# A change to a kernel

A Trainium2 kernel in raw Bass. Each change is traced through the code before it is run; then its result is given, and at the end why.

## The inputs

From the reference program:

~~~python
D_MODEL = 1024
BATCH = 1
SEQ = 1024
DEPTH = 1
D_MIX = D_MODEL
D_HGRN = D_MIX // 2
D_CONV = D_MIX - D_HGRN
HGRN_HEAD_DIM = 128
HGRN_HEADS = D_HGRN // HGRN_HEAD_DIM
CHUNK = 64
CONV_WIDTH = 31
CONV_PAD = CONV_WIDTH // 2
N_IN = 5 * D_HGRN + 2 * D_CONV
PEER_HEADS = 8
PEER_KEYS = 128
PEER_EXPERTS = PEER_KEYS * PEER_KEYS
PEER_TOPK = 16
PEER_DKEY = 256
PEER_HALF = PEER_DKEY // 2
PEER_BLOCK = 128
EPS = 1e-6
kernel_name = 'hgrn2_conformer_peer_hybrid_encoder'
_drawn_inputs = setup_inputs
def setup_inputs(seed: int = 0) -> dict:
    key = jax.random.key(seed)
    ks = jax.random.split(key, 24)
    nrm = jax.random.normal
    f32 = jnp.float32
    Dm = D_MODEL
    return {
        'x': nrm(ks[0], (BATCH, SEQ, Dm), f32),
        'c': nrm(ks[1], (BATCH, Dm), f32),
        'ada_w': nrm(ks[2], (DEPTH, Dm, 6 * Dm), f32) * (0.5 * Dm ** -0.5),
        'ada_b': nrm(ks[3], (DEPTH, 6 * Dm), f32) * 0.02,
        'norm_mix_g': 1.0 + 0.05 * nrm(ks[4], (DEPTH, Dm), f32),
        'w_in': nrm(ks[5], (DEPTH, Dm, N_IN), f32) * Dm ** -0.5,
        'lb_gamma_fwd': 0.1 * nrm(ks[6], (DEPTH + 1, D_HGRN), f32),
        'lb_gamma_bwd': 0.1 * nrm(ks[7], (DEPTH + 1, D_HGRN), f32),
        'hgrn_norm_g': 1.0 + 0.05 * nrm(ks[8], (DEPTH, D_HGRN), f32),
        'conv_w': nrm(ks[9], (DEPTH, CONV_WIDTH, D_CONV), f32) * CONV_WIDTH ** -0.5,
        'conv_b': 0.02 * nrm(ks[10], (DEPTH, D_CONV), f32),
        'conv_ln_g': 1.0 + 0.05 * nrm(ks[11], (DEPTH, D_CONV), f32),
        'conv_ln_b': 0.02 * nrm(ks[12], (DEPTH, D_CONV), f32),
        'w_out': nrm(ks[13], (DEPTH, D_MIX, Dm), f32) * D_MIX ** -0.5,
        'norm_ffn_g': 1.0 + 0.05 * nrm(ks[14], (DEPTH, Dm), f32),
        'peer_wq': nrm(ks[15], (DEPTH, Dm, PEER_HEADS * PEER_DKEY), f32) * Dm ** -0.5,
        'peer_keys1': nrm(ks[16], (DEPTH, PEER_KEYS, PEER_HALF), f32) * PEER_HALF ** -0.5,
        'peer_keys2': nrm(ks[17], (DEPTH, PEER_KEYS, PEER_HALF), f32) * PEER_HALF ** -0.5,
        'peer_u': nrm(ks[18], (DEPTH, PEER_EXPERTS, Dm), f32) * Dm ** -0.5,
        'peer_v': nrm(ks[19], (DEPTH, PEER_EXPERTS, Dm), f32),
        'final_ada_w': nrm(ks[20], (Dm, 2 * Dm), f32) * (0.5 * Dm ** -0.5),
        'final_ada_b': 0.02 * nrm(ks[21], (2 * Dm,), f32),
        'final_norm_g': 1.0 + 0.05 * nrm(ks[22], (Dm,), f32),
    }
def setup_inputs(seed=0):
    import zlib
    import numpy as np
    out = dict(_drawn_inputs(seed))
    spreads = {}
    factors = {'norm_mix_g': 2.798,
     'lb_gamma_fwd': 8.0,
     'lb_gamma_bwd': 8.0,
     'hgrn_norm_g': 3.813,
     'conv_b': 16.163,
     'conv_ln_g': 11.946,
     'conv_ln_b': 29.683,
     'norm_ffn_g': 3.073}
    for name, (base, spread) in spreads.items():
        noise = np.random.default_rng([zlib.crc32(name.encode()), seed]).standard_normal(out[name].shape)
        drawn = base * np.exp(spread * noise) if base else spread * noise
        out[name] = __import__('jax').numpy.asarray(drawn.astype(out[name].dtype))
    for name, factor in factors.items():
        out[name] = (out[name] * factor).astype(out[name].dtype)
    return out
~~~

## The kernel

This version passes the check below. Parts that the changes do not touch are left out, as marked.

~~~python
from contextlib import ExitStack
import numpy as np
import concourse.bass as bass
from concourse import mybir
F32 = mybir.dt.float32
BF16 = mybir.dt.bfloat16
F32R = mybir.dt.float32r
U32 = mybir.dt.uint32
I32 = mybir.dt.int32
ALU = mybir.AluOpType
ACT = mybir.ActivationFunctionType
AX = mybir.AxisListType
P = 128
T = 1024
D = 1024
DC = D // P
HALF = 512
HEADS = 4
CHUNK = 64
# ... lines 20 to 29 left out
NT = len(TILES)
# ... lines 31 to 36 left out
PH = 8
KEYS = 128
TOPK = 16
NB = T // P
WT = 32
# ... lines 42 to 51 left out
KB = 1024
BASE = 16512
R0 = BASE
F0 = BASE + 128 * KB
# ... lines 56 to 67 left out
def step1(nc, m, io, sem):
    at = m.at
# ... lines 70 to 80 left out
    with ctx:
        m.hold = ExitStack()
        ps = m.ps = [m.hold.enter_context(nc.psum_tensor(f"s1_ps{v}", [P, T], F32)) for v in range(2)]
# ... lines 84 to 93 left out
        w_in, w_rounded = [sem(f"s1_w_in{s}") for s in range(2)], sem("s1_w_r")
# ... lines 95 to 175 left out
        def _(pe):
# ... lines 177 to 188 left out
            for n, ks in enumerate(ADA_PIECES):
                for v in range(2):
                    pe.wait_ge(ada_in[2 * n + v], 16)
                for k in ks:
                    for v in range(2):
                        for h in range(2):
                            part = 32 * (2 * v + h)
# ... lines 196 to 264 left out
        self.hi, self.lo = m.w_hi, m.w_lo
        self.arrived = [sem(f"{name}_arrived{s}") for s in range(2)]
        self.rounded, self.split, self.used = sem(f"{name}_rounded"), sem(f"{name}_split"), sem(f"{name}_used")
# ... lines 268 to 285 left out
def project(pe, out, w_hi, w_lo, x_hi, x_lo, ks=range(DC), halves=range(2), first=0, last=DC - 1):
# ... lines 287 to 305 left out
def scan_of(m, dve, d):
    low = m.head.low[d]
    b = low[:, :].rearrange("p (n c) -> p n c", c=CHUNK)
    mid, last = (CHUNK // 2 - 1, CHUNK - 1) if d == 0 else (CHUNK // 2, 0)
# ... lines 310 to 316 left out
def front(nc, m, io, sem):
    at, col = m.at, m.col
# ... lines 319 to 344 left out
    with ctx:
# ... lines 346 to 403 left out
        def _(sp):
            for n in range(2, NT):
# ... lines 406 to 411 left out
                src = io["w_in"][n + 2] if n + 2 < NT else io["w_out"][n + 2 - NT]
# ... lines 413 to 455 left out
        def _(pe):
            def project_part(n, ks):
# ... lines 458 to 465 left out
                hi, lo = m.first if n == 2 else (w.hi[n % 2], w.lo[n % 2])
# ... lines 467 to 472 left out
            def ada_rows(k):
# ... lines 474 to 479 left out
                for v in range(2):
                    for h in range(2):
                        part = 32 * (2 * v + h)
# ... lines 483 to 629 left out
        def _(act):
            def round_tile(n):
                w.round(act, n // 2, n % 2)
# ... lines 633 to 660 left out
            def value(h):
                n = tile_of("v", h)
                act.wait_ge(w.used, n + 3)
# ... lines 664 to 668 left out
            def keep_value():
                n = tile_of("v", 1)
                act.wait_ge(w.used, n + 3)
# ... lines 672 to 677 left out
            def gate(h):
                n = tile_of("g", h)
                act.wait_ge(w.used, n + 3)
# ... lines 681 to 692 left out
            def power(h, d):
                act.wait_ge(prep[d], h + 1)
                last = CHUNK - 1 if d == 0 else 0
# ... lines 696 to 796 left out
            act.wait_ge(w.used, tile_of("fb", 1) + 3)
# ... lines 798 to 851 left out
            act.wait_ge(w.used, NT + 2)
            for i, k in enumerate(FROM_DRAM):
                act.wait_ge(mix_in[i], 16)
                act.activation(m.hn_hi[:, :, k, :], two(raw[i][:, :]), ACT.Copy).then_inc(mix_hi, 1)
            square_of(3)
            act.wait_ge(second_in, 16)
            act.activation(m.second[0][:, :, :], next_w[0][:, :, :], ACT.Copy).then_inc(second_hi, 1)
            root_of(3)
            act.wait_ge(done, HEADS)
            act.activation(m.hn_hi[:, :, HEADS - 1, :], two(o[:, :]), ACT.Copy).then_inc(mix_hi, 1)
            act.wait_ge(stored, 16 * (HEADS - 1))
        @block.vector
        def _(dve):
# ... lines 865 to 872 left out
            def scale(h):
                dve.wait_ge(q_ready, h + 1)
                for d in range(2):
                    dve.wait_ge(ku_power[d], h + 1)
                    dve.tensor_tensor(ku[d][:, :], ku[d][:, :], kk[d][:, :], ALU.mult).then_inc(ku_ready[d], 1)
# ... lines 878 to 886 left out
            def gated(c):
# ... lines 888 to 890 left out
                src = abuf if c else ps[1]
                dve.tensor_tensor(hp[:, PAD:PAD + T], src[:, :], sig[:, :], ALU.mult).then_inc(glu_done, 1)
                dve.drain()
            def remainder(n):
                dve.wait_ge(w.rounded, n + 1)
                dve.tensor_tensor(w.lo[n % 2][:, :, :], w.raw[n % 2][:, :, :], w.hi[n % 2][:, :, :].bitcast(F32),
                                  ALU.subtract).then_inc(split_dve, 1)
# ... lines 898 to 952 left out
            for c in range(CONV_C):
                dve.tensor_tensor(acc[:, c, :], acc[:, c, :], r[:, :], ALU.mult).then_inc(xr, 1)
            dve.wait_ge(st_zero, 1)
            for h in range(HEADS):
# ... lines 957 to 967 left out
                for part in range(4):
                    if part == 2:
                        dve.tensor_tensor(st_both[:, :, :], st[0][:, :, :], st[1][:, :, :], ALU.add)
                    for odd in range(2):
                        dve.wait_ge(pm_ready[odd], 8 * h + 5 + part)
# ... lines 973 to 987 left out
                else:
                    for i, k in enumerate(FROM_DRAM):
                        if i % 2:
                            dve.wait_ge(mix_hi, i + 1)
                            dve.tensor_tensor(m.hn_lo[:, :, k, :], two(raw[i][:, :]), m.hn_hi[:, :, k, :].bitcast(F32),
                                              ALU.subtract).then_inc(lo_dve, 1)
# ... lines 994 to 1004 left out
            dve.tensor_tensor(m.hn_lo[:, :, HEADS - 1, :], two(o[:, :]), m.hn_hi[:, :, HEADS - 1, :].bitcast(F32),
                              ALU.subtract).then_inc(lo_dve, 1)
def step4(nc, m, io, sem):
    at = m.at
# ... lines 1009 to 1020 left out
    with ctx:
        ps = m.ps
        m.pu = m.hold.enter_context(nc.psum_tensor("s4_pu", [P, 2, HALF], F32))
# ... lines 1024 to 1026 left out
        w_in = [sem(f"s4_w_in{s}") for s in range(2)]
# ... lines 1028 to 1032 left out
        def parts(j):
            return (out_hi[j], out_lo[j]) if j < 5 else (m.w_hi[j - 5], m.w_lo[j - 5])
# ... lines 1035 to 1037 left out
        def _(sp):
            def load_w(j):
                if j >= 2:
                    sp.wait_ge(split, j - 1)
                src = io["w_out"][j + 3] if j < 5 else io["wq"][j - 5]
                sp.dma_start(raw(j)[:, :, :], src).then_inc(w_in[(j + 1) % 2], 16)
            load_w(1)
            for i, (k, h) in enumerate(ITEMS):
                sp.wait_ge(h1_ready, 1 if i < 2 else 2 if i < 4 else i - 1)
                sp.dma_start(x[:, i % 4, :], io["xT"][k][:, h * HALF:(h + 1) * HALF]).then_inc(x_in[i % 4], 16)
# ... lines 1048 to 1056 left out
        def _(act):
            def round_tile(j):
                if j:
                    act.wait_ge(w_in[(j + 1) % 2], 16 * ((j + 1) // 2))
                act.activation(parts(j)[0][:, :, :], raw(j)[:, :, :], ACT.Copy).then_inc(rounded, 1)
# ... lines 1062 to 1092 left out
        def _(pool):
            for j in range(7):
                pool.wait_ge(rounded, j + 1)
                hi, lo = parts(j)
                pool.tensor_tensor(lo[:, :, :], raw(j)[:, :, :], hi[:, :, :].bitcast(F32), ALU.subtract).then_inc(split, 1)
        @block.tensor
        def _(pe):
            def tile_half(i):
# ... lines 1101 to 1104 left out
                hi, lo = m.second if k == 2 else parts(k - 3)
                project(pe, ps[k % 2], hi, lo, m.hn_hi, m.hn_lo, halves=(h,)).then_inc(summed, 1)
# ... lines 1107 to 1124 left out
        def _(dve):
            def residual(i):
# ... lines 1127 to 1129 left out
                dve.scalar_tensor_tensor(h1[:, h, k, :], ps[k % 2][:, h * HALF:(h + 1) * HALF], m.mods[:, 2, k:k + 1],
                                         x[:, i % 4, :], ALU.mult, ALU.add).then_inc(h1_ready, 1)
# ... lines 1132 to 1139 left out
            def remainder(k):
                dve.wait_ge(y_hi, k + 1)
                dve.scalar_tensor_tensor(m.hn_lo[:, 0, k, :], y[:, k, :], m.mods[:, 3, k:k + 1],
                                         m.hn_hi[:, 0, k, :].bitcast(F32), ALU.add, ALU.subtract).then_inc(y_lo, 1)
            for k in range(2):
                dve.scalar_tensor_tensor(h1[:, :, k, :], two(ps[k][:, :]), m.mods[:, 2, k:k + 1], x[:, 2 * k:2 * k + 2, :],
                                         ALU.mult, ALU.add).then_inc(h1_ready, 1)
# ... lines 1147 to 1172 left out
        def buffer(name, shape, dt=F32):
# ... lines 1174 to 1184 left out
PICK_STEPS = 6
# ... lines 1186 to 1227 left out
RANKED = (0, 1, 2, 4, 5, 6, 3, 7)
MADE_PICKS = 2
QT = 2 * PH
DENSE = (4, 5, 6, 7)
RING = 8
SIDE = 2
SIDE_ROWS = 40
def wanted(m):
# ... lines 1236 to 1238 left out
    first = (SIDE_ROWS, 0, 0, 0)
    for rounds, blocks, skip in ((V_LEAD, 3, (0, 0, 0)), (P - SIDE_ROWS - V_LEAD, 4, (V_LEAD, V_LEAD, V_LEAD, 0))):
# ... lines 1241 to 1243 left out
        m -= rounds * blocks
    if m < 3 * SIDE_ROWS:
        i, b = divmod(m, 3)
# ... lines 1247 to 1254 stand in the diff
SIDE_AT, SIDE_TILES = 26, 74
def hot_tile(a, r):
    return HOT_AT[a] + r * HOT_TILES[a] // 16
def hot_batches(n):
    return [(a, r) for a in range(len(DENSE)) for r in range(16) if hot_tile(a, r) == n]
def rank_tile(i, x):
    if i < MADE_PICKS:
        return 4 - QT + x - 24
    return RANK_AT + (i - MADE_PICKS) * RANK_TILES + x * RANK_TILES // 32
def rank_steps(n):
    return [(i, x) for i in range(1, len(RANKED)) for x in range(24 if i < MADE_PICKS else 0, 32) if rank_tile(i, x) == n]
# ... lines 1266 to 1278 stand in the diff
    WG = 8
    slot = [at(f"s6_slot{s}", [P, D], F32, (R0, R0 + 32 * KB, F0 + 64 * KB)[s // 4] + 4 * KB * (s % 4)) for s in range(RING + SIDE)]
    hB = at("s6_hB", [P, SPARSE, D], F32, R0 + 80 * KB)
    sc = [at(f"s6_sc{s}", [P, 2 * PH, KEYS], F32, R0 + (96, 54)[s] * KB) for s in range(2)]
    eq = at("s6_eq", [P, TOPK, P], BF16, R0 + 48 * KB)
    diag = [at(f"s6_diag{s}", [P, P], F32, R0 + 52 * KB + 512 * s) for s in range(4)]
    q = [at(f"s5_q{s}", [P, HALF], F32, F0 + (32 + 2 * s) * KB) for s in range(2)]
    sc_made_here = at("s5_sc", [P, 2, SPARSE, KEYS], F32, F0 + 36 * KB)
    wb = [at(f"s6_wb{s}", [P, KEYS, WT], F32, F0 + 16 * KB * s) for s in range(2)]
    hot2 = [at(f"s6_hot2{s}", [P, 4, KEYS, 2], BF16, F0 + 32 * KB + 8 * KB * s) for s in range(2)]
    hotw = [[at(f"s6_hotw{s}{x}", [P, 4, KEYS, 2], BF16, F0 + (34 + 8 * s + 2 * x) * KB) for x in range(3)] for s in range(2)]
# ... lines 1290 to 1303 stand in the diff
    end = 0
    def small(name, shape, dt=F32):
        nonlocal end
        t = at(f"s6_{name}", shape, dt, end)
        end += -(-int(np.prod(shape[1:])) * (2 if dt == BF16 else 4) // 32) * 32
        return t
    end = R0 + 117 * KB + 512
    half = [small(f"half{s}", [P, P], U32) for s in range(2)]
    halff = [small(f"halff{s}", [P, P], BF16) for s in range(2)]
    pair = small("pair", [P, 2, P])
    assert end <= R0 + 120 * KB
    part = [at(f"s6_part{s}", [P, P], F32, F0 + 62 * KB + 512 * s) for s in range(4)]
# ... lines 1316 to 1331 left out
    with ctx:
        pu = m.pu
        pw = ctx.enter_context(nc.psum_tensor("s6_pw", [P, 2, HALF], F32))
        ph, py = m.ps
        landed = [sem(f"s6_landed{s}") for s in range(RING + SIDE)]
        taken, side_done = sem("s6_taken"), sem("s6_side_done")
        row_ready, ranked = sem("s6_row_ready"), sem("s6_ranked")
        sc_in, sc_used = [sem(f"s6_sc_in{s}") for s in range(2)], sem("s6_sc_used")
# ... lines 1340 to 1343 left out
        u_in = [sem(f"s6_u_in{s}") for s in range(UR)]
        hn_ready, u_done, gelu_done = sem("s6_hn_ready"), sem("s6_u_done"), sem("s6_gelu_done")
        xn_made = sem("s6_xn_made")
        g_stored = [sem(f"s6_g_stored{s}") for s in range(2)]
        w_stored = [sem(f"s6_w_stored{s}") for s in range(2)]
        sd_made, sd_taken, sd_stored = sem("s6_sd_made"), sem("s6_sd_taken"), [sem(f"s6_sd_stored{s}") for s in range(2)]
        hot_ready, hot1_ready, later_ready = sem("s6_hot_ready"), sem("s6_hot1_ready"), sem("s6_later_ready")
        pw_full = [sem(f"s6_pw_full{s}") for s in range(2)]
        pw_free = [sem(f"s6_pw_free{s}") for s in range(2)]
        v_in = [sem(f"s6_v_in{s}") for s in range(VR)]
# ... lines 1354 to 1359 stand in the diff
            [sem(f"s6_{n}{h}") for h in range(2)] for n in ("h2", "sqr", "ss", "root", "xn", "done", "st"))
        wq = Weights(m, sem, "s5w", raw_weights(m, "s5w", F0 + 40 * KB))
        q_ready, sc_made, sc_taken = (sem(f"s5_{n}") for n in ("qr", "scm", "sct"))
        sc_stored = [sem(f"s5_stored{s}") for s in range(2)]
        block = ctx.enter_context(nc.Block())
        w4 = m.w.rearrange("c p (k t) -> p c k t", t=WT)
        UNITS = 33
        def bank(c):
            return (pw[:, 0, :], pw[:, 1, :], pu[:, 0, :], pu[:, 1, :], py[:, 0:HALF], py[:, HALF:D],
                    ph[:, 0:HALF], ph[:, HALF:D])[c]
# ... lines 1370 to 1374 left out
        @block.sync
        def _(sp):
            for h in range(1, PH):
# ... lines 1378 to 1391 stand in the diff
                        if i == MADE_PICKS + 1:
                            for s in range(2):
                                sp.wait_ge(sd_stored[s], 16 * QT // 2)
                        elif i >= MADE_PICKS + 2:
                            sp.wait_ge(sc_used, i - MADE_PICKS - 1)
# ... lines 1397 to 1422 stand in the diff
                sp.dma_start(vt[n % VR][:, :, :], io["v_tiles"][V_TILES[VG * n] // VG]).then_inc(v_in[n % VR], 16)
# ... lines 1424 to 1446 stand in the diff
                for k in range(DC):
                    sp.wait_ge(done[h], k + 1)
                    sp.dma_start(io["out"][k][:, h * HALF:(h + 1) * HALF], y[:, h, k, :]).then_inc(stored[h], 16)
# ... lines 1450 to 1452 left out
        def _(pool):
            def gather(s, kind, b, j):
                pool.indirect_dma_start(out=slot[s][:, :], out_offset=None, in_=io[kind],
# ... lines 1456 to 1464 left out
            def fetch_side(j):
                if j >= SIDE:
                    pool.wait_ge(side_done, j - SIDE + 1)
# ... lines 1468 to 1483 left out
        def _(pe):
            def turn_h(b, out):
                t = slice(b * P, (b + 1) * P)
                for k in range(DC):
                    d = slice(k * P, (k + 1) * P)
                    pe.matmul(out[:, d], m.hn_hi[:, 0, k, t], m.turn[:, :], start=True, stop=False)
                    mm = pe.matmul(out[:, d], m.hn_lo[:, 0, k, t], m.turn[:, :], start=False, stop=True)
# ... lines 1491 to 1501 stand in the diff
                pe.wait_ge(gelu_done, i + 1)
                if i >= 2:
                    pe.wait_ge(sd_taken, i - 1)
                for b in range(NB - SPARSE):
                    c = slice(b * P, (b + 1) * P)
                    mm = pe.matmul(pw[:, i % 2, c], gst[i % 2][:, c], m.keysT[:, i % 2, :], start=True, stop=True)
                mm.then_inc(sd_made, 1)
            def open_unit(unit):
                if unit < 2:
                    pe.wait_ge(sd_taken, QT - 1 + unit)
                else:
                    pe.wait_ge(pw_free[unit % 2], unit // 2)
# ... lines 1514 to 1533 left out
            def add_side(j):
# ... lines 1535 to 1540 left out
                mm.then_inc(side_done, 1)
# ... lines 1542 to 1550 left out
            pe.sem_inc(wq.used, 2)
            for s in range(2):
                scores(0, s)
            for h in range(1, PH):
                for s in range(2):
                    wq.ready(pe, h, s)
                    pe.wait_ge(q_ready, h * 2 + s + 1)
                    project(pe, pu[:, s, :], wq.hi[s], wq.lo[s], m.hn_hi, m.hn_lo, halves=(0,)).then_inc(wq.used, 1)
# ... lines 1559 to 1563 left out
            pe.wait_ge(q_ready, 2 * PH + 2)
            turn_h(3, pu[:, :, :].rearrange("p a t -> p (a t)"))
            pe.wait_ge(sc_taken, 2 * PH + 2)
# ... lines 1567 to 1569 left out
            for n in range(-QT, KEYS):
# ... lines 1571 to 1573 left out
                for a in range(len(DENSE)):
# ... lines 1575 to 1578 left out
                for j in range(SIDE_ROWS):
                    if side_tile(j) == n:
                        add_side(j)
            for s in range(2):
# ... lines 1583 to 1588 stand in the diff
                        if c == 2:
                            pe.wait_ge(gelu_done, QT + KEYS)
                        elif c == 4:
                            pe.wait_ge(y_taken, 1)
                        elif c == 6:
                            pe.wait_ge(taken, number["u", SPARSE - 1, P - 1] + 1)
                    mm = pe.matmul(bank(c), vt[n // VG % VR][:, n % VG, c * P:(c + 1) * P], ct[:, n % CR, :],
# ... lines 1596 to 1598 left out
                if n < KEYS - 1:
                    mm.then_inc(v_done, 1)
            pe.drain().then_inc(v_done, 1)
# ... lines 1602 to 1621 left out
            squares(1, range(4, DC))
            pe.wait_ge(h2_ready[1], DC)
            squares(0, range(DC))
        @block.scalar
# ... lines 1626 to 1633 stand in the diff
                    return
                if n >= 2:
                    act.wait_ge(g_stored[n % 2], 16 * (n // 2))
                else:
                    act.wait_ge(sd_made, QT + n - 1)
                act.activation(gst[n % 2][:, :], pu[:, n % 2, :], ACT.Gelu).then_inc(gelu_done, 1)
                act.wait_ge(gelu_done, QT + n + 1)
                act.dma_start(m.g[n], gst[n % 2][:, :]).then_inc(g_stored[n % 2], 16)
            def dense_query(i):
                act.wait_ge(u_done, i + 1)
                if i >= 2:
                    act.wait_ge(sd_made, i - 1)
                act.activation(gst[i % 2][:, :], pu[:, i % 2, :], ACT.Copy).then_inc(gelu_done, 1)
# ... lines 1647 to 1660 left out
            def evacuate(a, r):
                n = 16 * a + r
                chunk = n // 4
                if n % 4 == 0 and chunk >= 2:
                    act.wait_ge(w_stored[chunk % 2], 16 * (chunk // 2))
                for h in range(2):
                    unit = UNITS * a + 1 + 2 * r + h
                    act.wait_ge(pw_full[unit % 2], unit // 2 + 1)
                    t = (n % 4) * 8 + 4 * h
# ... lines 1670 to 1676 stand in the diff
                       .then_inc(w_stored[chunk % 2], 16)
            def later_parts(a, r):
                n = 16 * a + r
                act.wait_ge(hot1_ready, n + 1)
                if n >= 2:
                    unit = UNITS * ((n - 2) // 16) + 2 + 2 * ((n - 2) % 16)
# ... lines 1683 to 1689 left out
            def gelu_rows(b):
                act.wait_ge(taken, number["u", b, P - 1] + 1)
                act.activation(dot[b][:, :], dot[b][:, :], ACT.Gelu).then_inc(gelu_dot, 1)
            def diagonal(j):
                if j == 0:
                    act.wait_ge(coef_ready, 1)
                if j >= 4:
                    act.wait_ge(side_done, j - 3)
                act.activation(diag[j % 4][:, :], m.ident[:, :], ACT.Copy, scale=dot[0][:, j:j + 1]).then_inc(diag_ready, 1)
            def take_y():
                act.wait_ge(side_done, SIDE_ROWS)
                act.activation(hB[:, 0, :], py[:, :], ACT.Copy).then_inc(y_taken, 1)
            def query(h, s):
                act.wait_ge(wq.used, h * 2 + s + 3)
                if h:
                    act.wait_ge(sc_made, h * 2 + s - 1)
                act.activation(q[s][:, :], pu[:, s, :], ACT.Copy).then_inc(q_ready, 1)
# ... lines 1707 to 1710 left out
            for h in range(PH):
# ... lines 1712 to 1718 left out
                act.activation(hn[:, h, :], hn[:, h, :], ACT.Identity, bias=m.mods[:, 3, h:h + 1]).then_inc(hn_ready, 1)
            for turned, b, src in ((1, 1, py[:, :]), (3, 3, pu[:, :, :].rearrange("p a t -> p (a t)")),
                                   (4, 2, pw[:, :, :].rearrange("p a t -> p (a t)"))):
                act.wait_ge(h_turned, turned)
                act.activation(hB[:, b, :], src, ACT.Copy).then_inc(h_kept, 1)
            softmax(0)
            for s in range(2):
                act.wait_ge(sc_stored[s], 16 * PH)
            done_rows = 0
            for n in range(-QT, KEYS):
# ... lines 1729 to 1745 left out
                for j in range(SIDE_ROWS):
                    if side_tile(j) == n + 1:
                        diagonal(j)
                if n == side_tile(SIDE_ROWS - 1) + 2:
                    take_y()
# ... lines 1751 to 1758 stand in the diff
                    act.activation(sq[h][:, k, :], y[:, h, k, :], ACT.Square).then_inc(sq_ready[h], 1)
            def take_turned(b):
                act.wait_ge(y_turned, b + 1)
                for h in range(2):
                    o = act.activation(y[:, 0, 4 * h:4 * h + 4, b * P:(b + 1) * P],
                                       (pw if h else pu)[:, b % 2, :].rearrange("p (k t) -> p k t", t=P), ACT.Copy)
# ... lines 1765 to 1783 left out
        def _(dve):
# ... lines 1785 to 1823 left out
            def ranked_key(i, s, step):
                shape = [P, TOPK, P // 2, 2]
# ... lines 1826 to 1850 left out
            def rows(i):
                dve.scalar_tensor_tensor(row[RANKED[i]][:, :], pair[:, 0, :], float(KEYS), pair[:, 1, :],
                                         ALU.mult, ALU.add).then_inc(row_ready, 1)
            def ranking(i, x):
                if x < 3 * PH:
                    if x == 0:
                        dve.wait_ge(sc_in[i % 2], 16 * ((i - MADE_PICKS) // 2 + 1))
                    pair, step = divmod(x, PICK_STEPS)
                    pick_step(dve, [(m.picks[i % MADE_PICKS], h, h % 2, sc[i % 2][:, 2 * h:2 * h + 2, :])
                                    for h in (2 * pair, 2 * pair + 1)], step)
                elif x == 24:
                    if i >= MADE_PICKS:
                        dve.drain().then_inc(sc_used, 1)
# ... lines 1864 to 1870 left out
            def take_picks(a):
# ... lines 1872 to 1879 left out
                dve.drain().then_inc(pw_free[unit % 2], 1)
# ... lines 1881 to 1886 left out
            def one_hots(a, r):
                n = 16 * a + r
                shape = [P, 4, KEYS, 2]
# ... lines 1890 to 1906 left out
            def sparse(i):
# ... lines 1908 to 1925 left out
                if b == 0 and j == SIDE_ROWS:
                    dve.wait_ge(y_taken, 1)
                dve.wait_ge(landed[i % RING], 16 * (i // RING + 1))
                if j == 0:
                    dve.tensor_scalar(y, s, dot[b][:, j:j + 1], None, ALU.mult).then_inc(taken, 1)
                else:
                    if j > (0 if b else SIDE_ROWS):
# ... lines 1933 to 1946 stand in the diff
                dve.wait_ge(w_in[i // WG % 2], 16 * (i // (2 * WG) + 1))
# ... lines 1948 to 1956 stand in the diff
                dve.tensor_copy(iota2[:, :, t], m.iota[:, :])
            dve.sem_inc(sc_taken, 2)
            dve.drain()
            for h in range(PH):
                for s in range(2):
# ... lines 1962 to 1966 left out
                    if not s:
                        dve.scalar_tensor_tensor(hn[:, h, :], m.h1_half[:, 1, h, :], m.mods[:, 4, h:h + 1], m.r[:, 1, :],
                                                 ALU.mult, ALU.mult).then_inc(xn_made, 1)
# ... lines 1970 to 1975 left out
            for n in range(-QT, KEYS):
# ... lines 1977 to 1985 left out
                            coefficients(0)
                for a in range(len(DENSE)):
                    if n == HOT_AT[a] - 1:
# ... lines 1989 to 2009 stand in the diff
            dve.wait_ge(sparse_in, 16)
            dve.wait_ge(y_out, SPARSE)
            for k in range(DC):
                residual(0, k)
            for h in (1, 0):
                dve.wait_ge(root[h], 1)
                for k in range(DC):
                    dve.scalar_tensor_tensor(y[:, h, k, :], y[:, h, k, :], m.mods[:, 7, k:k + 1], spread[h][:, :], ALU.mult,
                                             ALU.mult).then_inc(xn_ready[h], 1)
    m.hold.close()
STEPS = (step1, front, step4, step6)
def encoder_layer(nc, io, out, steps=4, scratch="Internal"):
    m = Mem()
    m.at = lambda name, shape, dt, off: nc.alloc_sbuf_tensor_at(name, shape, dt, offset=off)
    m.arena = nc.alloc_sbuf_tensor("arena", [P, (C0 + CB - BASE) // 4], F32)
    free = C0
    def constant(name, shape, dt=F32):
# ... lines 2027 to 2044 left out
    m.hn_hi = m.at("hn_hi", [P, 2, DC, HALF], F32R, R0)
    m.hn_lo = m.at("hn_lo", [P, 2, DC, HALF], F32R, R0 + 32 * KB)
    m.w_hi = [m.at(f"w_hi{s}", [P, DC, P], F32R, R0 + 64 * KB + s * 8 * KB) for s in range(2)]
    m.w_lo = [m.at(f"w_lo{s}", [P, DC, P], F32R, R0 + 68 * KB + s * 8 * KB) for s in range(2)]
    m.head = head_inputs(m)
    m.picks = [Picks(m, R0 + 104 * KB + 6144 * s, s) for s in range(MADE_PICKS)]
    m.y = m.at("y", [P, 2, DC, HALF], F32, R0 + 48 * KB)
    m.col = lambda name: m.cols[:, COL[name][0]:COL[name][1]]
    dram = lambda name, shape: nc.dram_tensor(name, shape, F32, kind=scratch).ap()
# ... lines 2054 to 2060 stand in the diff
        def sem(name):
            sems.append(nc.alloc_semaphore(name))
            return sems[-1]
        step(nc, m, io if n < 3 else {**io, "out": out}, sem)
        nc.clear_and_free_semaphores(sems)
        nc.all_engine_barrier()
def kernel(**inputs):
# ... lines 2068 to 2071 left out
    io = {k: nc.dram_tensor(f"in_{k}", v.shape, mybir.dt.from_np(v.dtype), kind="ExternalInput").ap()
# ... lines 2073 to 2078 left out
def layouts(inputs):
# ... lines 2080 to 2083 left out
    w = tiles(a["w_in"][0])
# ... lines 2085 to 2094 left out
    out = {
        "xT": a["x"][0].T.reshape(DC, P, T),
        "cols": cols,
        "ada": mods.reshape(DC, P, 8, D).transpose(2, 1, 0, 3),
        "w_in": w[order],
        "w_out": tiles(a["w_out"][0]),
        "wq": tiles(a["peer_wq"][0]),
        "keysT": np.stack([a["peer_keys1"][0].T, a["peer_keys2"][0].T], axis=1),
# ... lines 2103 to 2108 stand in the diff
~~~

## The check

Each version is built for the chip and then run in the instruction-level simulator with its race detector on. The run must end, and the outputs must be finite and agree with the reference within bounds. A version can fail by a data race, a semaphore race, a deadlock, NaN or inf, wrong values, a read of memory that it has not written, or a refusal by the build. The simulator fills memory that was never written with NaN and refuses most reads of bytes that still belong to an earlier tile.

## Change 1, to the kernel above

~~~diff
--- before.py
+++ after.py
@@ -1247,8 +1247,13 @@
         return "v", 1 + b, P - SIDE_ROWS + i - (V_LEAD if b == 2 else 0)
     return "v", 3, P - V_LEAD + m - 3 * SIDE_ROWS
 V_LEAD = 6
-KEPT = 8
-V_TILES = list(range(KEYS - KEPT, KEYS)) + list(range(KEYS - KEPT))
+KEPT_CT = 8
+KEPT = 12
+V_TILES = list(range(KEYS - 8, KEYS)) + list(range(KEYS - 12, KEYS - 8)) + list(range(KEYS - 16, KEYS - 12)) + list(range(KEYS - 16))
+KEPT_W = 2
+SPLIT_V = 120
+def in_parts(n):
+    return n < SPLIT_V and n % 4 == 3
 SPARSE_OPS = 2 * SPARSE * P - SIDE_ROWS
 RANK_AT, RANK_TILES = -9, 17
 HOT_AT, HOT_TILES = (28, 54, 79, 101), (20, 20, 18, 17)
@@ -1266,13 +1271,13 @@
 def sparse_by(n):
     tenths = 0
     for t in range(-QT, n + 1):
-        tenths += 42 if t < 2 else 33 if t < 30 else 35 if t < 93 else 43 if t < 118 else 39
+        tenths += 43 if t < 2 else 34 if t < 30 else 36 if t < 93 else 44 if t < 118 else 40
     return tenths // 10
 def side_tile(j):
     return SIDE_AT + j * SIDE_TILES // SIDE_ROWS
 def step6(nc, m, io, sem):
     at = m.at
-    UR = 4
+    UR = 2
     VG, VR = 4, 2
     CR = 8
     GR = 6
@@ -1290,14 +1295,19 @@
     hot1 = [at(f"s6_hot1{s}", [P, 4, KEYS, 2], BF16, F0 + (48, 60)[s] * KB) for s in range(2)]
     gst = [at(f"s6_gst{s}", [P, HALF], F32, F0 + 50 * KB + 2 * KB * s) for s in range(2)]
     sd = [at(f"s6_sd{s}", [P, NB - SPARSE, KEYS], F32, F0 + 32 * KB + 2 * KB * s) for s in range(2)]
-    ut = [at(f"s6_ut{s}", [P, DC, P], F32, R0 + 64 * KB + 4 * KB * s) for s in range(UR)]
+    ut = [at(f"s6_ut{s}", [P, 2, DC, P], F32, R0 + 64 * KB + 8 * KB * s) for s in range(UR)]
     hn = at("s6_hn", [P, DC, HALF], F32, R0 + 16 * KB)
     ct = at("s6_ct", [P, CR, HALF], F32, R0 + 48 * KB)
-    vt = [at(f"s6_vt{s}", [P, VG, D], F32, (F0, R0 + 64 * KB)[s]) for s in range(VR)]
+    vt = [at(f"s6_vt{s}", [P, VG, D], F32, (F0 + 56 * KB, R0 + 64 * KB)[s]) for s in range(VR)]
     gr = [at(f"s6_gr{s}", [P, 2, HALF], F32, (R0 + 96 * KB if s < 2 else R0 + 8 * KB) + 4 * KB * s) for s in range(GR)]
-    wr = [at(f"s6_wr{s}", [P, HALF // WT - 1, WG, WT], F32, (R0 + 104 * KB, F0 + 32 * KB)[s]) for s in range(2)]
+    wr = [at(f"s6_wr{s}", [P, HALF // WT - KEPT_W, WG, WT], F32, (R0 + 104 * KB, F0 + 32 * KB)[s]) for s in range(2)]
+    wb_kept = at("s6_wb_kept", [P, KEPT_W, KEYS, WT], F32, F0)
+    v_lo = [at(f"s6_v_lo{s}", [P, VG, D], F32R, (F0 + 56 * KB, R0 + 64 * KB)[s]) for s in range(VR)]
+    v_hi = at("s6_v_hi", [P, D], F32R, F0 + 46 * KB)
+    ct_lo = at("s6_ct_lo", [P, CR, HALF], F32R, R0 + 48 * KB)
+    ct_hi = [at(f"s6_ct_hi{s}", [P, HALF], F32R, F0 + (50 + 2 * s) * KB) for s in range(2)]
     y = m.y
-    h1_dense = [at(f"s6_h1_dense{i}", [P, n, HALF], F32, F0 + o * KB) for i, (n, o) in enumerate(((4, 64), (2, 60), (2, 48)))]
+    h1_dense = at("s6_h1_dense", [P, DC, HALF], F32, F0 + 56 * KB)
     h1_sparse = at("s6_h1_sparse", [P, DC, HALF], F32, R0 + 16 * KB)
     sq = [at(f"s6_sq{h}", [P, DC, HALF], F32, o) for h, o in ((0, R0 + 104 * KB), (1, F0 + 32 * KB))]
     spread = [at(f"s6_spread{h}", [P, HALF], F32, R0 + 32 * KB + 2 * KB * h) for h in range(2)]
@@ -1354,6 +1364,8 @@
         g_in = [sem(f"s6_g_in{s}") for s in range(GR)]
         w_in = [sem(f"s6_w_in{s}") for s in range(2)]
         product = sem("s6_product")
+        v_rounded, v_split = sem("s6_v_rounded"), sem("s6_v_split")
+        ct_rounded, ct_split = sem("s6_ct_rounded"), sem("s6_ct_split")
         v_done, made = sem("s6_v_done"), sem("s6_made")
         dense_in, sparse_in = sem("s6_dense_in"), sem("s6_sparse_in")
         h2_ready, sq_ready, ss_ready, root, xn_ready, done, stored = (
@@ -1378,14 +1390,16 @@
                 for s in range(2):
                     wq.load(sp, h, s, io["wq"][h * 2 + s])
             for n in range(-QT, KEYS):
-                i = n + QT
-                if i >= UR:
-                    sp.wait_ge(u_done, i - UR + 1)
-                else:
-                    sp.wait_ge(wq.used, 2 * PH + 1 + i // 2)
-                sp.dma_start(ut[n % UR][:, :, :], io["wq"][i] if n < 0 else io["u_tiles"][n]).then_inc(u_in[n % UR], 16)
+                pair = (n + QT) // 2
+                if n % 2 == 0:
+                    if pair >= UR:
+                        sp.wait_ge(u_done, 2 * (pair - UR + 1))
+                    else:
+                        sp.wait_ge(wq.used, 2 * PH + 1 + pair)
+                    src = io["wq"][n + QT:n + QT + 2].rearrange("a p k e -> p a k e") if n < 0 else io["u_tiles"][n // 2]
+                    sp.dma_start(ut[pair % UR][:, :, :, :], src).then_inc(u_in[pair % UR], 16)
                 for i in range(MADE_PICKS, len(RANKED)):
-                    if n == (UR - QT if i == MADE_PICKS else UR if i == MADE_PICKS + 1 else rank_tile(i - 2, 24) + UR):
+                    if n == (4 - QT if i == MADE_PICKS else 4 if i == MADE_PICKS + 1 else rank_tile(i - 2, 24) + 4):
                         if i == MADE_PICKS:
                             for s in range(2):
                                 sp.wait_ge(sc_stored[s], 16 * PH)
@@ -1397,26 +1411,29 @@
                         sp.dma_start(sc[i % 2][:, :, :], m.scores[RANKED[i]]).then_inc(sc_in[i % 2], 16)
             def load_w(g):
                 if g == 0:
-                    sp.wait_ge(w_stored[0], 16 * (HALF // WT) // 2)
-                    sp.wait_ge(w_stored[1], 16 * ((HALF // WT) // 2 - 1))
+                    for s in range(2):
+                        sp.wait_ge(w_stored[s], 16 * (HALF // WT - KEPT_W) // 2)
                     sp.wait_ge(ranked, len(DENSE))
                     sp.wait_ge(row_ready, SPARSE)
                 elif g >= 2:
                     sp.wait_ge(product, WG * (g - 1))
-                n = V_TILES[WG * g]
-                sp.dma_start(wr[g % 2][:, :, :, :], w4[:, 0:HALF // WT - 1, n:n + WG, :]).then_inc(w_in[g % 2], 16)
+                n = V_TILES[WG * g] // WG * WG
+                sp.dma_start(wr[g % 2][:, :, :, :], w4[:, :, n:n + WG, :]).then_inc(w_in[g % 2], 16)
             def load_g(p):
+                n = V_TILES[KEPT_CT + 2 * p]
                 for s in range(2):
-                    sp.wait_ge(g_stored[s], 16 * (p + 1))
-                if p == 0:
-                    sp.wait_ge(sc_used, len(RANKED) - MADE_PICKS)
-                elif p == 2:
+                    sp.wait_ge(g_stored[s], 16 * (n // 2 + 1))
+                if p == 2:
                     sp.wait_ge(u_done, QT + KEYS)
                 elif p >= GR:
-                    sp.wait_ge(product, KEPT + 2 * (p - GR + 1))
-                sp.dma_start(gr[p % GR][:, :, :], m.g[2 * p:2 * p + 2].rearrange("a p t -> p a t")).then_inc(g_in[p % GR], 16)
+                    sp.wait_ge(product, KEPT_CT + 2 * (p - GR + 1))
+                sp.dma_start(gr[p % GR][:, :, :], m.g[n:n + 2].rearrange("a p t -> p a t")).then_inc(g_in[p % GR], 16)
             def load_v(n):
-                if n == 1:
+                if n == 0:
+                    for s in range(2):
+                        sp.wait_ge(pw_free[s], UNITS * len(DENSE) // 2)
+                    sp.wait_ge(side_done, SIDE_ROWS)
+                elif n == 1:
                     sp.wait_ge(u_done, QT + KEYS)
                 if n >= VR:
                     sp.wait_ge(v_done, VG * (n - VR + 1))
@@ -1424,23 +1441,19 @@
             load_w(0)
             for n in range(VR):
                 load_v(n)
-            for p in range(GR):
+            for p in range((KEPT - KEPT_CT) // 2, GR):
                 load_g(p)
             load_w(1)
             for n in range(KEYS - VG * VR):
                 if n % VG == VG - 1:
                     load_v(n // VG + VR)
-                if n % 2 == 0 and n >= KEPT and (n - KEPT) // 2 + GR < (KEYS - KEPT) // 2:
-                    load_g((n - KEPT) // 2 + GR)
+                if n % 2 == 0 and n >= KEPT_CT and (n - KEPT_CT) // 2 + GR < (KEYS - KEPT_CT) // 2:
+                    load_g((n - KEPT_CT) // 2 + GR)
                 if n % WG == 3 and n // WG + 2 < KEYS // WG:
                     load_w(n // WG + 2)
             back = m.h1.rearrange("k p t -> p k t")
-            sp.wait_ge(product, KEYS - 4)
-            k = 0
-            for part in h1_dense:
-                n = part.shape[1]
-                sp.dma_start(part[:, :, :], back[:, k:k + n, HALF:T]).then_inc(dense_in, 16)
-                k += n
+            sp.wait_ge(v_done, KEYS - VG)
+            sp.dma_start(h1_dense[:, :, :], back[:, :, HALF:T]).then_inc(dense_in, 16)
             sp.wait_ge(product, KEYS)
             sp.dma_start(h1_sparse[:, :, :], back[:, :, 0:HALF]).then_inc(sparse_in, 16)
             for h in (1, 0):
@@ -1491,11 +1504,12 @@
                 mm.then_inc(h_turned, 1)
             def u_tile(n):
                 i = n + QT
-                pe.wait_ge(u_in[n % UR], 16 * (i // UR + 1))
+                if n % 2 == 0:
+                    pe.wait_ge(u_in[i // 2 % UR], 16 * (i // (2 * UR) + 1))
                 if i >= 2:
                     pe.wait_ge(gelu_done, i - 1)
                 for k in range(DC):
-                    mm = pe.matmul(pu[:, n % 2, :], ut[n % UR][:, k, :], hn[:, k, :],
+                    mm = pe.matmul(pu[:, n % 2, :], ut[i // 2 % UR][:, n % 2, k, :], hn[:, k, :],
                                    start=(k == 0), stop=(k == DC - 1))
                 mm.then_inc(u_done, 1)
             def dense_scores(i):
@@ -1583,6 +1597,17 @@
                 pe.wait_ge(pw_free[s], UNITS * len(DENSE) // 2)
             for n in range(KEYS):
                 pe.wait_ge(v_in[n // VG % VR], 16 * (n // (VG * VR) + 1))
+                if in_parts(n):
+                    pe.wait_ge(v_split, n // 4 + 1)
+                    pe.wait_ge(ct_split, n // 4 + 1)
+                    lo, x_hi, x_lo = v_lo[n // VG % VR][:, n % VG, :], ct_hi[n // 4 % 2][:, :], ct_lo[:, n % CR, :]
+                    for c in range(DC):
+                        d = slice(c * P, (c + 1) * P)
+                        pe.matmul(bank(c), v_hi[:, d], x_hi, start=False, stop=False)
+                        pe.matmul(bank(c), v_hi[:, d], x_lo, start=False, stop=False)
+                        mm = pe.matmul(bank(c), lo[:, d], x_hi, start=False, stop=False)
+                    mm.then_inc(v_done, 1)
+                    continue
                 pe.wait_ge(product, n + 1)
                 for c in range(DC):
                     if n == 0:
@@ -1626,8 +1651,13 @@
         def _(act):
             def gelu_tile(n):
                 act.wait_ge(u_done, QT + n + 1)
-                if n >= KEYS - KEPT:
+                if KEYS - KEPT <= n < KEYS - KEPT_CT:
                     if n == KEYS - KEPT:
+                        act.wait_ge(sc_used, len(RANKED) - MADE_PICKS)
+                    act.activation(gr[(n - KEYS + KEPT) // 2][:, n % 2, :], pu[:, n % 2, :], ACT.Gelu).then_inc(gelu_done, 1)
+                    return
+                if n >= KEYS - KEPT_CT:
+                    if n == KEYS - KEPT_CT:
                         act.wait_ge(ranked, len(DENSE))
                         act.wait_ge(side_done, SIDE_ROWS)
                     act.activation(ct[:, n % CR, :], pu[:, n % 2, :], ACT.Gelu).then_inc(gelu_done, 1)
@@ -1670,7 +1700,7 @@
                     act.activation(wb[chunk % 2][:, :, t:t + 4].rearrange("p k t -> p t k"),
                                    pw[:, unit % 2, :].rearrange("p (t k) -> p t k", t=4), ACT.Copy)\
                         .then_inc(pw_free[unit % 2], 1)
-                if n % 4 == 3 and chunk + 1 < HALF // WT:
+                if n % 4 == 3 and chunk + KEPT_W < HALF // WT:
                     for unit in (UNITS * a + 1 + 2 * r, UNITS * a + 2 + 2 * r):
                         act.wait_ge(pw_free[unit % 2], unit // 2 + 1)
                     act.dma_start(m.w[chunk], wb[chunk % 2][:, :, :].rearrange("p k t -> p (k t)"))\
@@ -1751,8 +1781,24 @@
             for b in range(done_rows, SPARSE):
                 gelu_rows(b)
             for s in range(2):
-                act.wait_ge(w_stored[s], 16 * ((HALF // WT) // 2 - s))
+                act.wait_ge(w_stored[s], 16 * (HALF // WT - KEPT_W) // 2)
                 act.wait_ge(g_stored[s], 16 * (KEYS - KEPT) // 2)
+            def round_product(n):
+                act.wait_ge(product, n + 1)
+                if n >= 8:
+                    act.wait_ge(v_done, n - 7)
+                act.activation(ct_hi[n // 4 % 2][:, :], ct[:, n % CR, :], ACT.Copy).then_inc(ct_rounded, 1)
+            def round_tile(n):
+                act.wait_ge(v_in[n // VG % VR], 16 * (n // (VG * VR) + 1))
+                if n >= VG:
+                    act.wait_ge(v_done, n - VG + 1)
+                act.activation(v_hi[:, :], vt[n // VG % VR][:, n % VG, :], ACT.Copy).then_inc(v_rounded, 1)
+            round_tile(3)
+            for n in range(KEYS):
+                if in_parts(n):
+                    round_product(n)
+                if n >= 7 and in_parts(n - 2):
+                    round_tile(n - 2)
             def square(h, ks):
                 for k in ks:
                     act.wait_ge(h2_ready[h], k + 1)
@@ -1933,14 +1979,14 @@
                         dve.wait_ge(taken, number["v", b, j - 1] + 1)
                     dve.scalar_tensor_tensor(y, s, dot[b][:, j:j + 1], y, ALU.mult, ALU.add).then_inc(taken, 1)
             def product_of(i):
-                n, last = V_TILES[i], HALF - WT
+                n, last = V_TILES[i], HALF - KEPT_W * WT
+                pair = (i - KEPT_CT) // 2
                 if i < KEPT:
                     dve.wait_ge(gelu_done, QT + n + 1)
-                    g = ct[:, i, :]
                 else:
-                    pair = (i - KEPT) // 2
-                    dve.wait_ge(g_in[pair % GR], 16 * (pair // GR + 1))
-                    g = gr[pair % GR][:, i % 2, :]
+                    loads = pair // GR + (0 if pair % GR < (KEPT - KEPT_CT) // 2 else 1)
+                    dve.wait_ge(g_in[pair % GR], 16 * loads)
+                g = ct[:, i, :] if i < KEPT_CT else gr[pair % GR][:, i % 2, :]
                 if i == 0:
                     for s in range(2):
                         dve.wait_ge(pw_free[s], UNITS * len(DENSE) // 2)
@@ -1948,9 +1994,9 @@
                 if i >= CR:
                     dve.wait_ge(v_done, i - CR + 1)
                 parts = lambda ap: ap.rearrange("p (c t) -> p c t", t=WT)
-                dve.tensor_tensor(ct[:, i % CR, last:HALF], g[:, last:HALF], wb[1][:, n, :], ALU.mult)
+                dve.tensor_tensor(parts(ct[:, i % CR, last:HALF]), parts(g[:, last:HALF]), wb_kept[:, :, n, :], ALU.mult)
                 dve.tensor_tensor(parts(ct[:, i % CR, 0:last]), parts(g[:, 0:last]),
-                                  wr[i // WG % 2][:, :, i % WG, :], ALU.mult)
+                                  wr[i // WG % 2][:, :, n % WG, :], ALU.mult)
                 dve.drain().then_inc(product, 1)
             for t in range(2):
                 dve.tensor_copy(count[:, :, t], m.iota[:, 0:TOPK])
@@ -1989,21 +2035,34 @@
                         take_picks(a)
                 for a, r in hot_batches(n):
                     one_hots(a, r)
+            def product_rest(n):
+                dve.wait_ge(ct_rounded, n // 4 + 1)
+                dve.tensor_tensor(ct_lo[:, n % CR, :], ct[:, n % CR, :], ct_hi[n // 4 % 2][:, :].bitcast(F32),
+                                  ALU.subtract).then_inc(ct_split, 1)
+            def tile_rest(n):
+                dve.wait_ge(v_rounded, n // 4 + 1)
+                dve.tensor_tensor(v_lo[n // VG % VR][:, n % VG, :], vt[n // VG % VR][:, n % VG, :],
+                                  v_hi[:, :].bitcast(F32), ALU.subtract).then_inc(v_split, 1)
             LEAD = 6
             dve.wait_ge(side_done, SIDE_ROWS)
             for i in range(LEAD):
                 product_of(i)
+            product_rest(3)
             for n in range(KEYS):
                 if n + LEAD < KEYS:
                     product_of(n + LEAD)
+                if n and in_parts(n + LEAD - 1):
+                    product_rest(n + LEAD - 1)
+                if in_parts(n + 2):
+                    tile_rest(n + 2)
                 while asked < sparse_by_v(n):
                     sparse(asked)
                     asked += 1
             def residual(h, k):
-                part = h1_sparse[:, k, :] if h == 0 else (h1_dense[0][:, k, :] if k < 4 else h1_dense[k // 2 - 1][:, k % 2, :])
+                part = h1_sparse[:, k, :] if h == 0 else h1_dense[:, k, :]
                 dve.scalar_tensor_tensor(y[:, h, k, :], bank(k) if h else y[:, 0, k, :], m.mods[:, 5, k:k + 1], part,
                                          ALU.mult, ALU.add).then_inc(h2_ready[h], 1)
-            dve.wait_ge(dense_in, 16 * len(h1_dense))
+            dve.wait_ge(dense_in, 16)
             for k in range(DC):
                 dve.wait_ge(made, k + 1)
                 residual(1, k)
@@ -2054,7 +2113,7 @@
     m.mix = dram("s_mix", [2 * HEADS, P, T])
     m.h1 = dram("s_h1", [DC, P, T])
     m.g = dram("s_g", [KEYS, P, HALF])
-    m.w = dram("s_w", [HALF // WT, P, KEYS * WT])
+    m.w = dram("s_w", [HALF // WT - KEPT_W, P, KEYS * WT])
     m.scores = dram("s_scores", [NB, P, 2 * PH, KEYS])
     for n, step in enumerate(STEPS[:steps]):
         sems = []
@@ -2103,6 +2162,6 @@
         "u": a["peer_u"][0],
         "v": a["peer_v"][0],
         "v_tiles": a["peer_v"][0].reshape(KEYS // 4, 4, KEYS, D).transpose(0, 2, 1, 3),
-        "u_tiles": a["peer_u"][0].reshape(KEYS, KEYS, DC, P).transpose(0, 3, 2, 1),
+        "u_tiles": a["peer_u"][0].reshape(KEYS // 2, 2, KEYS, DC, P).transpose(0, 4, 1, 3, 2),
     }
     return {k: np.ascontiguousarray(v) for k, v in out.items()}
~~~

### Trace

1. The diff, in order.
- Constants: `KEPT_CT` 8, `KEPT` 12, `KEPT_W` 2, a new `V_TILES`, and `in_parts(n)`. `sparse_by` rates rise.
- `ut` becomes two 8 KB pair slots. `vt[0]` moves from F0 to F0+56K. `wr` has 14 chunks. New names: `wb_kept`, `v_lo`, `v_hi`, `ct_lo`, `ct_hi`. `h1_dense` is one tensor.
- Four new semaphores.
- SP: paired u loads, and altered `load_w`, `load_g`, `load_v` and `h1_dense` load.
- PE: `u_tile` indices and a three-product branch.
- ACT: gelu of 116..119 into `gr`, one more kept chunk, and rounding work.
- DVE: `product_of`, `product_rest`, `tile_rest`, `residual`.
- DRAM: `m.w` has 14 chunks; `u_tiles` is laid out by pairs.

2. Is `V_TILES` a permutation that the slices respect? It is 120..127, 116..119, 112..115, 0..111: 128 entries.
- `load_v(2)` takes 116//4=29 and `load_v(3)` takes 28.
- `load_w(1)` takes 116//8*8=112. i=8..11 use n%8=4..7 and i=12..15 use 0..3. From i=16, n%8=i%8.

All indices agree.

3. Paired u loads. For n=-16 and n=-14, `wq.used` is awaited at 17 and 18; the slots R0+64..72K and 72..80K are exactly the `w_hi`/`w_lo` pairs 0 and 1. Pair 2 waits `u_done` 2, so both tiles of pair 0 are done. PE waits 16*(i//4+1): i=0 gives 16, i=4 gives 32 on slot 0. The last is i=142, pair 71, slot 1, value 16*36; slot 1 receives 36 loads. The host layout [64, P, 2, DC, KEYS] matches `ut`. `src` for n<0 is `wq[n+16:n+18]`, up to 14:16 of 16. The score loads stay at offset 4, now literal, and by then SP has already issued at least the tiles it had issued before. No stall appears.

4. Kept chunks. Chunks 0..13 are stored, seven per parity. Chunk 14 waits 16*7 on `w_stored[0]` before `wb[0]` is overwritten, and chunk 15 the same on parity 1. `load_w` and the closing ACT wait use 16*14//2=112, which is reachable. `wb_kept` spans F0..F0+32K: row 0 is `wb[0]` (chunk 14), row 1 `wb[1]` (chunk 15). Tokens 448..511 split as (2,32). `product_of(0)` still waits both `pw_free` totals. The old `vt[0]` sat over `wb[0]`, so its move is needed and done.

5. Kept gelus in `gr`. Tiles 116..119 go to `gr[0]`, `gr[1]` at R0+96..104K, the bytes of `sc[0]`. ACT waits `sc_used` 6, and the last increment comes after a drain at rank_tile(7,24)=-9+85+12=88, before tile 116. Product i=8 reads pair 0 after `gelu_done`. Pair 2 has loads=1, pair 6 has loads=1 on `g_in[0]`, pair 8 has 2. `load_g(6)` waits product 10, after i=8 and 9. `g_stored` for n=112 needs 57 and for n=114 needs 58; 116 stored tiles give 58 per parity. The stores on one slot are serialised by ACT's wait before each gelu, so partial DMA increments cannot mix. `load_g(2)` waits all `u_done`, protecting `hn`; the later ones follow on SP.

6. Who owned the new buffers?
- `wr[1]` is 14 KB, F0+32..46K. `v_hi` is 46..50K, over `hotw[1][2]` and `hot1[0]`. `round_tile(3)` waits `v_in[0]`, whose load waited both `pw_free` at 66, so every hot product has been evacuated.
- `ct_hi` is 50..54K, over `gst`; ACT waits both `g_stored` totals first.
- `vt[0]` is F0+56..72K: `hot1[1]` at 60 is covered by `pw_free`, and side slots 8 and 9 at 64..72 by `side_done` 40.
- `part` at 62..64 and whatever sits at 56..60 are used in left-out lines. `load_w(0)` has waited `ranked` and `row_ready` on the same queue, but lines 1316 to 1331 are not printed, so this stays open. The old `h1_dense` skipped 52..60K, which makes the gap noteworthy.

7. Rounding pipeline by hand. ACT order: rt3, rp3, rp7, rt7 (n=9), rp11, rt11, ... rp119, rt119 (n=121).
- DVE makes products 0..5. `product_rest(3)` needs `ct_rounded` 1: rt3 needs the V load, rp3 needs product 4. Satisfied.
- n=1: `tile_rest(3)` needs `v_rounded` 1. n=2: product 8 needs `v_done` 1; `product_rest(7)` needs rp7, which needs product 8 in count, present since i=7.
- PE tile 3 has `v_split` 1 and `ct_split` 1. n=5: product 11 needs `v_done` 4; `tile_rest(7)` needs rt7, which needs `v_done` 4.
- n=6: `product_rest(11)` needs rp11: product 12 in count and `v_done` 4. n=9: product 15 needs 8, tile 7 is supplied.
- Last: `product_rest(119)` at n=114, `tile_rest(119)` at n=117; both are within range.

There is no circular wait.

8. Could ACT reach rounding too late? It runs `gelu_rows` first, needing all u rows taken. The visible v counts in `wanted`, 18+328+120+6=472, fit u being numbers 0..511. The new `sparse_by(127)` is (774+952+2268+1100+400)//10=549, above 512, so DVE has taken them before the v phase.

9. Hazards of in-place splitting. `ct_lo` overwrites `ct` after `ct_rounded`, and the product itself was drained. Product i+8 waits `v_done`, after PE has read. `ct_hi` reuse: rp11 waits `v_done` 4, after tile 3 read it and `product_rest(3)` fed that tile. `v_hi` reuse waits `v_done` n-3, thus the previous split tile. `v_lo` is written after the ACT read; the next load into that slot waits `v_done`. The Trainium skill states that TensorE matmuls complete in program order, so the increment on the last matmul covers all 24.

10. Matmul legality. `v_hi`, `v_lo`, `ct_hi`, `ct_lo` are all F32R, produced by ACT Copy or DVE, as in `project`. start=False accumulates into banks opened at n=0, which is not in parts. Tile 127 is not in parts either, so the closing marks stay. hi·hi, hi·lo and lo·hi keep values close to fp32. `v_done` still counts one per tile.

11. Tail. `h1_dense` waits `v_done` 124, so group 30 (tiles 120..123, slot 0) is finished. 16 KB fits F0+56..72K, the old end. `sq[1]` overlaps `v_hi` only after `h2_ready`. `residual(1,k)` reads `h1_dense[:, k, :]` after `dense_in` 16, a single DMA.

12. Weighing. No printed line yields a fault. The riskiest access is the early load into `vt[0]`: `pw_free` at 66 and `side_done` at 40 close the visible owners, leaving F0+56..60K and `part` on unseen lines. If it failed, a race or overwritten data there would be met first. The forecast is a pass.

Verdict before the run: it passes the check (chance of passing: 75 in 100).

### Result

The version read memory that it had not written, or went out of bounds.

~~~text
RuntimeError: Attempt to read data for sbuf tensor s6_wb_kept_5180 (id: 180) accessed memory that's potentially conflicting with
  - s6_wb0_5150 (line 2082, 
~~~

## Trying a fix

The message, cut after `line 2082,`, refuses a read through `s6_wb_kept` of bytes still owned by `s6_wb0`. `evacuate` writes every chunk through `wb[chunk % 2]`: chunk 14 at F0, chunk 15 at F0+16K. The new first operation of `product_of` reads both through `wb_kept[:, :, n, :]`, a separate allocation at F0 that nothing writes. The addresses and the `pw_free` waits agree; the owner does not, and more waiting cannot change it. The line allocating `wb_kept` set this off. One allocation must serve the writes and the read. Making `wb[0]` and `wb[1]` its two halves supplies that and keeps the single two-chunk multiply. The other new aliases, `ct_lo`, `v_lo`, `v_hi` and `ct_hi`, are each written under the name through which they are read.

~~~diff
--- before.py
+++ after.py
@@ -1290,5 +1290,6 @@
     q = [at(f"s5_q{s}", [P, HALF], F32, F0 + (32 + 2 * s) * KB) for s in range(2)]
     sc_made_here = at("s5_sc", [P, 2, SPARSE, KEYS], F32, F0 + 36 * KB)
-    wb = [at(f"s6_wb{s}", [P, KEYS, WT], F32, F0 + 16 * KB * s) for s in range(2)]
+    wb_kept = at("s6_wb_kept", [P, KEPT_W, KEYS, WT], F32, F0)
+    wb = [wb_kept[:, s, :, :] for s in range(KEPT_W)]
     hot2 = [at(f"s6_hot2{s}", [P, 4, KEYS, 2], BF16, F0 + 32 * KB + 8 * KB * s) for s in range(2)]
     hotw = [[at(f"s6_hotw{s}{x}", [P, 4, KEYS, 2], BF16, F0 + (34 + 8 * s + 2 * x) * KB) for x in range(3)] for s in range(2)]
@@ -1302,5 +1303,4 @@
     gr = [at(f"s6_gr{s}", [P, 2, HALF], F32, (R0 + 96 * KB if s < 2 else R0 + 8 * KB) + 4 * KB * s) for s in range(GR)]
     wr = [at(f"s6_wr{s}", [P, HALF // WT - KEPT_W, WG, WT], F32, (R0 + 104 * KB, F0 + 32 * KB)[s]) for s in range(2)]
-    wb_kept = at("s6_wb_kept", [P, KEPT_W, KEYS, WT], F32, F0)
     v_lo = [at(f"s6_v_lo{s}", [P, VG, D], F32R, (F0 + 56 * KB, R0 + 64 * KB)[s]) for s in range(VR)]
     v_hi = at("s6_v_hi", [P, D], F32R, F0 + 46 * KB)
~~~

`evacuate`, the stores and `product_of` now reach F0..F0+32K through one tensor, so the refused read meets bytes its own name wrote. Both halves keep their addresses, and no semaphore count moves. Slicing a view again is already done with `g[:, last:HALF]`. The remaining risk lies in what the stop at the first product hid: the in-place splits and the early `vt[0]` load over F0+56K, whose owners are partly unprinted. A pass is likelier than not. Chance of passing: 77 in 100.

The patched version passed the check.

The run confirms that the ownership recorded for the kept chunks was the fault reported. Addresses, order and waits are unchanged, so the program does the same as before and only the check is quiet (the patched version was not run on a chip). The patch gives up no part of the change. "One allocation must serve the writes and the read" is too strong: `product_of` could also read `wb[0]` and `wb[1]` in separate multiplies, each under its own name.

## Why change 1 failed

The rule comes from the stated check, which refuses most reads of bytes that still belong to an earlier tile; ownership follows the tensor through which they were written. Before the change, `product_of` read the one kept chunk as `wb[1][:, n, :]`, the writer's own name. `product_of(0)` waits both `pw_free` totals in either version. By the code only the checker objects, since a chip would read the intended values; not run on a chip.

The trace in hindsight. Step 4 went wrong. It wrote "row 0 is `wb[0]` (chunk 14), row 1 `wb[1]` (chunk 15)" and then relied on the `pw_free` waits for the read. Those settle the order, but not under which tensor the bytes were written. The two `at(...)` lines with different names over F0, and the absence of any printed write to `wb_kept`, showed the refusal before the run.

Step 6 listed the owners of the new buffers but left `wb_kept` out, though it is the one new alias read without being written first.

Step 12 wrote "No printed line yields a fault" and forecast a pass. Both were false, since the read of `wb_kept` is printed in the diff. It also called the load into `vt[0]` the riskiest access. That placement at F0+56K stands unchanged in the patched version, which passes, so the doubt about F0+56..60K and `part` was no fault the check found.

To carry over. When a change adds a second SBUF tensor over bytes that another tensor fills, find a write under the new name before its first read; matching addresses and a correct wait do not satisfy this simulator. Views of one allocation do, and so does reading the bytes under the name through which they were written.
